# A change to a kernel

A Trainium2 kernel in raw Bass. Each change is traced through the code before it is run; then its result is given, and at the end why.

## The inputs

From the reference program:

~~~python
D_MODEL = 2048
BATCH = 1
SEQ = 512
DEPTH = 1
DEC_BATCH = 8
DEC_SEQ = 1
PAST_LEN = 1024
PAGE_SIZE = 128
MIX_WIDTH = D_MODEL
C_CONV = MIX_WIDTH // 2
N_HEADS = 8
HEAD_DIM = (MIX_WIDTH - C_CONV) // N_HEADS
ATTN_W = N_HEADS * HEAD_DIM
CONV_W = 31
N_IDX_HEADS = 16
D_IDX = 64
TOPK_MAX = 256
D_FF = 4 * D_MODEL
ROPE_THETA = 10000.0
EPS = 1e-6
Q_BLOCK = 128
IN_SPLITS = (C_CONV, 2 * C_CONV, 2 * C_CONV + ATTN_W, 2 * C_CONV + 2 * ATTN_W,
             2 * C_CONV + 3 * ATTN_W, 2 * C_CONV + 3 * ATTN_W + N_IDX_HEADS * D_IDX,
             2 * C_CONV + 3 * ATTN_W + N_IDX_HEADS * D_IDX + D_IDX)
D_IN = 2 * C_CONV + 3 * ATTN_W + N_IDX_HEADS * D_IDX + D_IDX + N_IDX_HEADS
kernel_name = 'hymba_conformer_dsa_step'
F32 = jnp.float32
_drawn_inputs = setup_inputs
def setup_inputs(seed: int = 0) -> dict:
    key = jax.random.key(seed)
    ks = iter(jax.random.split(key, 32))
    def nrm(shape, scale):
        return jax.random.normal(next(ks), shape, F32) * scale
    n_pages = PAST_LEN // PAGE_SIZE
    n_used = DEC_BATCH * n_pages
    n_pool = n_used + n_used // 4
    x_prompt = nrm((BATCH, SEQ, D_MODEL), 1.0)
    x_sample = nrm((DEC_BATCH, DEC_SEQ, D_MODEL), 1.0)
    cache_k = nrm((DEPTH, n_pool, PAGE_SIZE, N_HEADS, HEAD_DIM), 1.0)
    cache_v = nrm((DEPTH, n_pool, PAGE_SIZE, N_HEADS, HEAD_DIM), 1.0)
    cache_kidx = nrm((DEPTH, n_pool, PAGE_SIZE, D_IDX), 1.0)
    state_conv = nrm((DEPTH, DEC_BATCH, CONV_W - 1, C_CONV), 0.5)
    page_table = jax.random.permutation(next(ks), n_pool)[:n_used].reshape(DEC_BATCH, n_pages).astype(jnp.int32)
    c_prompt = nrm((BATCH, D_MODEL), 1.0)
    c_sample = nrm((DEC_BATCH, D_MODEL), 1.0)
    return {
        'x_prompt': x_prompt,
        'x_sample': x_sample,
        'cache_k': cache_k,
        'cache_v': cache_v,
        'cache_kidx': cache_kidx,
        'state_conv': state_conv,
        'page_table': page_table,
        'c_prompt': c_prompt,
        'c_sample': c_sample,
        'norm1_g': 1.0 + nrm((DEPTH, D_MODEL), 0.02),
        'w_ada': nrm((DEPTH, D_MODEL, 6 * D_MODEL), D_MODEL ** -0.5),
        'b_ada': nrm((DEPTH, 6 * D_MODEL), 0.02),
        'w_in': nrm((DEPTH, D_MODEL, D_IN), D_MODEL ** -0.5),
        'conv_w': nrm((DEPTH, CONV_W, C_CONV), CONV_W ** -0.5),
        'conv_b': nrm((DEPTH, C_CONV), 0.02),
        'conv_ln_g': 1.0 + nrm((DEPTH, C_CONV), 0.02),
        'conv_ln_b': nrm((DEPTH, C_CONV), 0.02),
        'w_out': nrm((DEPTH, MIX_WIDTH, D_MODEL), MIX_WIDTH ** -0.5),
        'norm2_g': 1.0 + nrm((DEPTH, D_MODEL), 0.02),
        'w_ff1': nrm((DEPTH, D_MODEL, D_FF), D_MODEL ** -0.5),
        'w_ff2': nrm((DEPTH, D_FF, D_MODEL), D_FF ** -0.5),
        'final_g': 1.0 + nrm((D_MODEL,), 0.02),
    }
def setup_inputs(seed=0):
    import zlib
    import numpy as np
    out = dict(_drawn_inputs(seed))
    spreads = {}
    factors = {'norm1_g': 2.83,
     'conv_b': 5.823,
     'conv_ln_g': 22.468,
     'conv_ln_b': 57.193,
     'norm2_g': 9.889,
     'final_g': 21.907}
    for name, (base, spread) in spreads.items():
        noise = np.random.default_rng([zlib.crc32(name.encode()), seed]).standard_normal(out[name].shape)
        drawn = base * np.exp(spread * noise) if base else spread * noise
        out[name] = __import__('jax').numpy.asarray(drawn.astype(out[name].dtype))
    for name, factor in factors.items():
        out[name] = (out[name] * factor).astype(out[name].dtype)
    return out
~~~

## The kernel

This version passes the check below. Parts that the changes do not touch are left out, as marked.

~~~python
import concourse.bass as bass
from concourse import mybir
F32 = mybir.dt.float32
F32R = mybir.dt.float32r
U32 = mybir.dt.uint32
I32 = mybir.dt.int32
ACT = mybir.ActivationFunctionType
ALU = mybir.AluOpType
AX = mybir.AxisListType.X
ds = bass.ds
P = 128
D = 2048
KT = D // P
NP = 512
NS = 8
N = NP + NS
NH = N // 2
QT = NP // P
# ... lines 19 to 21 left out
HI = 16
DI = 64
# ... lines 24 to 35 left out
FUTURE = -1.0e38
TAKEN_BELOW = -2.0e38
MASKED = -1.0e30
SCALE = 128.0 ** -0.5
UPT = 4
# ... lines 41 to 47 stand in the diff
U_ALL = U_FF + BLOCKS * U_BLOCK
MISC_COL = 6224 - P
MISC_SKIP = P - DI - HI
ADA_FIRST = 15
ADA_OUT = KT // 2 - 1
ADA_GAP = 24 - ADA_FIRST - ADA_OUT
def build(nc, a, o):
    def at(name, shape, dt, offset):
        return nc.alloc_sbuf_tensor_at(name, shape, dt, offset=offset)
# ... lines 57 to 61 left out
    def region(start):
        here = [start]
        def put(name, shape, dt=F32):
            t = at(name, shape, dt, here[0])
# ... lines 66 to 72 left out
    a_hi = keep("a_hi", [P, KT, N], F32R)
    a_lo = keep("a_lo", [P, KT, N], F32R)
# ... lines 75 to 79 left out
    ones = keep("ones", [P, P])
# ... lines 81 to 86 left out
    X = keep.here[0]
# ... lines 88 to 104 left out
    xT = sx("xT", [P, KT, N])
    stat = region(sx.here[0])
    rstd = stat("rstd", [P, N])
    sq = stat("sq", [P, 2, N])
    cwrow = at("cwrow", [W, C], F32, stat.here[0])
    t1 = stat("t1", [P, 2, N])
    prow = at("prow", [1, NS * PAGES], I32, stat.here[0])
    hs = stat("hs", [P, KT, NS])
    arow = stat("arow", [18, 512])
    csil = at("csil", [9, D], F32, XT)
    m0 = region(X)
    q = m0("q", [P, H, N])
    k = m0("k", [P, H, N])
    conv = m0("conv", [P, CT, N])
    qiw = [at("qiw0", [P, HI // 2, NP - P], F32R, X), at("qiw1", [P, HI // 2, NP - P], F32R, X + 2 * 16640)]
    qid = at("qid", [P, HI // 2, NS], F32, X + 12288)
    sc = m0("sc", [P, 1280])
    wtok = m0("wtok", [P, QT, HI])
# ... lines 123 to 127 left out
    sm = at("sm", [H, TOPS + 1], F32, m0.here[0])
    sidx = m0("sidx", [NS, TOPS + 8])
    pq = m0("pq", [P, HI, NS])
    e0 = region(m0.here[0])
    iu = at("iu", [NS, 2, TOPS], U32, e0.here[0])
    rope = e0("rope", [P, 4, N])
    sw = e0("sw", [P, 2, N])
    kv = e0("kv", [P, 2, N])
    kiT = e0("kiT", [DI, N])
    ki_hi = e0("ki_hi", [P, NP], F32R)
    ki_lo = e0("ki_lo", [P, NP], F32R)
    wiT = e0("wiT", [HI, N])
    kvst = at("kvst", [P, 2, QT * P], F32, X + 2 * 16640)
    kvsts = at("kvsts", [NS, 2, P], F32, X + 2 * 16640 + 4096)
# ... lines 142 to 147 stand in the diff
    qisb = e0("qisb", [P, 2, HI])
    wib = e0("wib", [HI, NS])
    caus = e0("caus", [P, P])
    onehot = e0("onehot", [HI, NS, NS])
    ptab = e0("ptab", [NS, PAGES], I32)
    ptf = e0("ptf", [NS, PAGES])
    i8 = e0("i8", [NS, 2, 8], U32)
    wis8 = e0("wis8", [NS, HI])
    nw = e0("nw", [NS, HI * NS])
# ... lines 157 to 159 left out
    vh = l0("vh", [P, QT, P])
    pr = l0("pr", [P, 1280])
    qh = l0("qh", [P, N])
# ... lines 163 to 165 left out
    ua = l0("ua", [P, N])
    sg = l0("sg", [P, N])
    ust = at("ust", [P, NS, W], F32, l0.here[0])
# ... lines 169 to 180 left out
    adl = at("adl", [P, 2, 4 * 512], F32, X + 16640)
    adl_hi = at("adl_hi", [P, 2, 4 * 512], F32R, X)
    adl_lo = at("adl_lo", [P, 2, 4 * 512], F32R, X + 2 * 16640)
    b_hi = at("b_hi", [P, FB, N], F32R, X)
# ... lines 185 to 190 left out
    ps = nc.alloc_psum_tensor("ps", [P, 8, 512], F32)
# ... lines 192 to 199 left out
    free_dve, free_act = sem("free_dve"), sem("free_act")
# ... lines 201 to 206 left out
    ada_hi_done, ada_lo_done, ada_used, ada_row, ada_tr, mod_done = (
        sem("ada_hi_done"), sem("ada_lo_done"), sem("ada_used"), sem("ada_row"), sem("ada_tr"), sem("mod_done"))
    sq_done, sq_summed, var_mm, var_done, std_done, rstd_done = (
        sem("sq_done"), sem("sq_summed"), sem("var_mm"), sem("var_done"), sem("std_done"), sem("rstd_done"))
    t1_done, nhi_done, nlo_done, gain_done = sem("t1_done"), sem("nhi_done"), sem("nlo_done"), sem("gain_done")
    hs_done, hs_hi, spilled, reloaded = sem("hs_done"), sem("hs_hi"), sem("spilled"), sem("reloaded")
    swapped, wi_ready, qi_hi_done, qi_lo_done, ki_hi_done, ki_lo_done = (
        sem("swapped"), sem("wi_ready"), sem("qi_hi_done"), sem("qi_lo_done"), sem("ki_hi_done"), sem("ki_lo_done"))
    mt_tr, mt_dve, mt_act, kidx_stored = sem("mt_tr"), sem("mt_dve"), sem("mt_act"), sem("kidx_stored")
    isc_done, isc_relu, isc_added = sem("isc_done"), sem("isc_relu"), sem("isc_added")
    qis_set, pq_done, nw_mm, nw_done, kraw_in = (
        sem("qis_set"), sem("pq_done"), sem("nw_mm"), sem("nw_done"), sem("kraw_in"))
# ... lines 219 to 240 left out
    def loop(eng, n, body, first=1, last=0):
        for i in range(min(first, n)):
            body(i)
        if n - first - last == 1:
            body(first)
        elif n - first - last > 1:
            with eng.Fori(first, n - last) as i:
                body(i)
        for i in range(max(n - last, first), n):
            body(i)
# ... lines 251 to 254 left out
    def two(t):
        return t.rearrange("p (h n) -> p h n", h=2)
# ... lines 257 to 271 left out
    with nc.Block() as block:
        @block.sync
        def _(sp):
# ... lines 275 to 286 left out
            for t in range(QT):
# ... lines 288 to 297 left out
            loop(sp, ADA_FIRST, load_ada)
# ... lines 299 to 303 left out
            def in_tile(T, col):
                load(T, lambda uu: w_in[:, uu, :, ds(col, P)])
            def ada_pair(c, e, n):
                for g in range(2):
                    if isinstance(n, int) and n == 0:
                        pass
                    elif isinstance(n, int) and n > 2 * ADA_OUT:
                        sp.wait_ge(ada_used, 4 * ADA_FIRST + 2 * (n - 1) + g + 1)
                    else:
# ... lines 313 to 320 stand in the diff
                sp.dma_start(rope[:, i, :], a[name]).then_inc(const_in, 16)
# ... lines 322 to 329 stand in the diff
                in_tile(T_CONV + 2 * j + 1, C + j * P)
            conv_tiles(0)
            def conv_loop(j):
                last = isinstance(j, int) and j == CT - 1
                if last:
                    load(T_OUT, lambda uu: w_out[:, (uu + 2) % 4, :, 0:P])
                else:
                    in_tile(T_CONV + 2 * j + 2, (j + 1) * P)
# ... lines 338 to 347 left out
                if last:
                    load(T_OUT + 1, lambda uu: w_out[:, (uu + 2) % 4, :, P:2 * P])
                else:
                    in_tile(T_CONV + 2 * j + 3, C + (j + 1) * P)
            loop(sp, CT, conv_loop, last=1)
            sp.wait_ge(s_mm, H)
            ada_pair(ADA_FIRST, 0, 0)
# ... lines 355 to 360 left out
            def out_tiles(i):
                for e in range(2):
                    load(T_OUT + 2 + 2 * i + e, lambda uu: w_out[:, (uu + 2) % 4, :, ds((2 + 2 * i + e) * P, P)],
                         waits=(0, 2, None, 3))
                    if not isinstance(i, int) or i > 0:
                        ada_pair(ADA_FIRST + i + e - 1, 1 - e, 2 * i + e - 1)
# ... lines 367 to 386 left out
        def _(pool):
            def split_lo(G, gp):
                for uu in range(4):
                    pool.wait_ge(hi_done, 4 * G + uu + 1)
                    nc.gpsimd.tensor_tensor(w_lo[:, 4 * gp + uu, :, :].rearrange("p k m -> p (k m)"), raw[:, uu, :],
                                            w_hi[:, 4 * gp + uu, :, :].rearrange("p k m -> p (k m)").bitcast(F32),
                                            ALU.subtract).then_inc(lo_done, 1)
# ... lines 394 to 396 left out
            nc.gpsimd.memset(ones[:], 1.0).then_inc(ones_set, 1)
# ... lines 398 to 443 left out
        def _(act):
            def copy(out, in_):
                return nc.scalar.activation(out, in_, ACT.Copy)
            def split_hi(G, gp, which=range(4)):
                for uu in which:
                    act.wait_ge(raw_landed[uu], 16 * (G + 1))
                    if not isinstance(G, int) or G >= 2:
                        act.wait_ge(split_used, 4 * G + uu - 7)
                    copy(w_hi[:, 4 * gp + uu, :, :].rearrange("p k m -> p (k m)"), raw[:, uu, :]).then_inc(hi_done, 1)
# ... lines 453 to 466 left out
            def hs_split(n):
                act.wait_ge(hs_done, n)
                copy(a_hi[:, :, NP:N], hs[:]).then_inc(hs_hi, 1)
# ... lines 470 to 503 left out
            loop(act, ADA_FIRST // 2 - 3, lambda i: ada_chunks(3 + i), first=0)
            ada_high(ADA_FIRST - 1)
            ada_rows(ADA_FIRST - 2, 1)
            split_hi(0, 0)
            ada_rows(ADA_FIRST - 1, 0)
            split_hi(1, 1)
            act.dma_start(xspill, xT[:].rearrange("p f n -> p (f n)")).then_inc(spilled, 16)
            act.wait_ge(ada_used, 4 * ADA_FIRST)
            hs_split(1)
            norm_hi(0, 0)
            def swap(T, tp, step):
                act.wait_ge(split_used, 4 * (T + 1))
                if not isinstance(T, int) or T >= 2:
                    act.wait_ge(free_dve, T - 1)
                for p0 in range(0, P, 2 * step):
# ... lines 519 to 537 stand in the diff
            split_hi(T_MISC + 2, 0)
# ... lines 539 to 577 stand in the diff
                if not isinstance(n, int) or n >= 2:
                    act.wait_ge(kv_stored[slot], 16 * (n - slot))
                copy(kvst[:, slot, :], ps[:, 4, :])
                copy(kvsts[:, slot, :], ps[0:NS, 5, 0:P]).then_inc(kv_staged, 1)
                act.wait_ge(kv_staged, n + 1)
# ... lines 583 to 585 left out
            def k_body(i):
                for e in range(2):
                    n = 2 * i + e
                    T, tp = T_K + n, (T_K + e) % 2
                    if not (isinstance(i, int) and n == 0):
                        kv_flush(n - 1, 1 - e, kv_out[0], kvs_out[0], n - 1)
                    swap(T, tp, 64)
                    split_hi(T + 2, tp)
                    act.wait_ge(free_dve, T + 1)
                    copy(pick(k, n), kv[:, tp, :]).then_inc(k_copied, 1)
            loop(act, 4, k_body)
            def v_body(i):
                for e in range(2):
                    n = 2 * i + e
                    T, tp = T_V + n, (T_V + e) % 2
# ... lines 601 to 606 left out
                    copy(two(kv[:, tp, :]), pair(tp))
                    copy(vs[:, ds(n, 1), :].rearrange("p a n -> p (a n)"),
                         pair(tp)[:, 1, NH - NS:NH]).then_inc(free_act, 1)
                    split_hi(T + 2, tp)
            loop(act, 4, v_body)
# ... lines 612 to 628 left out
            def conv_body(j):
# ... lines 630 to 651 left out
                copy(two(ua[:]), pair(pa)).then_inc(free_act, 1)
# ... lines 653 to 669 left out
                nc.scalar.activation(two(sg[:]), pair(1 - pa), ACT.Sigmoid).then_inc(free_act, 1)
# ... lines 671 to 686 left out
            for h in range(H):
                copy(a_hi[:, CT + h, :], q[:, h, :]).then_inc(mhi, 1)
# ... lines 689 to 693 left out
            for c in range(CT):
# ... lines 695 to 701 left out
                if c >= 1:
                    act.wait_ge(mix_done, c)
                    copy(a_hi[:, c - 1, :], conv[:, c - 1, :]).then_inc(mhi, 1)
            act.wait_ge(mix_done, CT)
            copy(a_hi[:, CT - 1, :], conv[:, CT - 1, :]).then_inc(mhi, 1)
            def ada_beside(i, e):
                for g in range(2):
                    act.wait_ge(adl_landed[g], 16 * (2 * i + e - 1))
                    act.wait_ge(ada_used, 4 * (ADA_FIRST + i - 1) + 2 * e + g - 1)
# ... lines 711 to 746 left out
            act.dma_start(grow[:], a["final_g"].rearrange("(a n) -> a n", a=1).broadcast_to([P, D])).then_inc(g_in, 16)
# ... lines 748 to 761 left out
            act.wait_ge(spilled, 16)
        @block.vector
        def _(dve):
# ... lines 765 to 772 left out
            V.tensor_tensor(cT[:, :, 9:18], c_ps, cT[:, :, 0:9].bitcast(F32), ALU.subtract).then_inc(c_ready, 1)
# ... lines 774 to 784 left out
            dve.wait_ge(x_tr, 4 * QT + 1)
            V.tensor_copy(xT[:, :, NP:N], ps[:, 4, 0:KT * NS].rearrange("p (f n) -> p f n", f=KT)).then_inc(x_copied_dve, 1)
            def inv_std(n, width):
                dve.wait_ge(sq_summed, (KT, KT + CT, 2 * KT + CT)[n - 1])
                V.tensor_scalar(two(t1[:, 1, :]), ps[:, 6:8, 0:NH], 1.0 / width, EPS, ALU.mult, ALU.add).then_inc(var_done, 1)
# ... lines 790 to 796 left out
                V.scalar_tensor_tensor(rstd[:], sq[:, 0, :], 1.5, rstd[:], ALU.add, ALU.mult).then_inc(rstd_done, 1)
# ... lines 798 to 805 left out
            def mods(c, bank):
# ... lines 807 to 810 left out
                V.tensor_tensor(mod[:, ds(4 * c, 4), :], mod[:, ds(4 * c, 4), :], parts[:, :, 9:18], ALU.add).then_inc(mod_done, 1)
# ... lines 812 to 837 left out
            def normed(n, shift, between=None):
                V.tensor_tensor(hs[:], xT[:, :, NP:N], rstd[:, NP:N].unsqueeze(1).broadcast_to([P, KT, NS]), ALU.mult)
# ... lines 840 to 842 left out
                V.tensor_tensor(hs[:], hs[:], mod[:, shift:shift + KT, 1:9], ALU.add).then_inc(hs_done, 1)
                dve.drain()
                def scaled(f):
                    if f >= 2:
                        dve.wait_ge(nlo_done, (KT + 1) * n + f)
# ... lines 848 to 851 left out
                def low(f):
                    dve.wait_ge(nhi_done, KT * n + f + 1)
                    V.scalar_tensor_tensor(a_lo[:, f, 0:NP], t1[:, f % 2, 0:NP], mod[:, shift + f, 0:1],
                                           a_hi[:, f, 0:NP].bitcast(F32), ALU.add, ALU.subtract).then_inc(nlo_done, 1)
# ... lines 856 to 859 left out
                V.tensor_tensor(a_lo[:, :, NP:N], hs[:], a_hi[:, :, NP:N].bitcast(F32), ALU.subtract).then_inc(nlo_done, 1)
# ... lines 861 to 864 left out
            dve.wait_ge(ada_used, 4 * ADA_FIRST)
            normed(0, 0, lambda: (mods(ADA_FIRST - 2, 3), mods(ADA_FIRST - 1, 2)))
            add_bias(32, 4 * ADA_FIRST)
            def rotate(T, tp, cos, out):
                dve.wait_ge(swapped, T + 1)
                V.tensor_tensor(two(kv[:, tp, :]), pair(tp), two(rope[:, cos, :]), ALU.mult)
                V.tensor_tensor(sw[:, tp, :], sw[:, tp, :], rope[:, cos + 1, :], ALU.mult)
# ... lines 872 to 895 stand in the diff
            dve.drain()
            V.tensor_tensor(kiT[:], kv[0:DI, 0, :], sw[0:DI, 0, :], ALU.add).then_inc(free_dve, 1)
# ... lines 898 to 917 stand in the diff
            dve.drain()
# ... lines 919 to 942 stand in the diff
                dve.drain()
                for t in range(1, QT):
                    s_t = sc[:, off[t]:off[t] + (t + 1) * P]
                    V.match_replace(s_t, m8[:, t, :], s_t, TAKEN)
                dve.drain()
            def q_body(i):
                for e in range(2):
                    b = 2 * i + e
                    T, tp = T_Q + b, (T_Q + e) % 2
                    rotate(T, tp, 0, pick(q, b))
                    dve.wait_ge(ssum, b + 1)
                    if isinstance(i, int) and b == 0:
                        V.tensor_copy(ssc[:, 0:512], ps[0:NS, 6, :])
                        V.tensor_copy(ssc[:, 512:1024], ps[0:NS, 7, :]).then_inc(sadd, 1)
                    else:
# ... lines 958 to 966 stand in the diff
                dve.drain()
                V.max_index(i8[:, 0, :], m8[0:NS, 0, :], ssc[:, 0:NK])
                dve.drain()
                V.match_replace(ssc[:, 0:NK], m8[0:NS, 0, :], ssc[:, 0:NK], TAKEN)
                V.tensor_copy(sidx[:, ds(r * 8, 8)], i8[:, 0, :])
                dve.drain()
            def k_body(i):
                for e in range(2):
                    n = 2 * i + e
                    T, tp = T_K + n, (T_K + e) % 2
# ... lines 977 to 979 left out
                    rotate(T, tp, 0, kv[:, tp, :])
                    top_rows(2 * n)
                    top_rows(2 * n + 1)
            loop(dve, 4, k_body)
            loop(dve, 16, lambda r: top_rows(16 + r), first=0)
# ... lines 985 to 991 left out
            V.scalar_tensor_tensor(fi[:, 1, :], fi[:, 0, :], -float(PAGE), sidx[:, 0:TOPS], ALU.mult, ALU.add)
            V.tensor_scalar(fi[:, 2, :], sidx[:, 0:TOPS], float(PAST), None, ALU.is_ge)
            for page in range(PAGES):
                V.tensor_scalar(fi[:, 3, :], fi[:, 0, :], float(page), ptf[:, page:page + 1], ALU.is_equal, ALU.mult)
                dve.drain()
                V.scalar_tensor_tensor(fi[:, 1, :], fi[:, 3, :], float(PAGE), fi[:, 1, :], ALU.mult, ALU.add)
# ... lines 998 to 1000 left out
            V.tensor_tensor(pq[:, 0:H, :], q[:, :, NP:N], k[:, :, NP:N], ALU.mult).then_inc(idx_ready, 1)
# ... lines 1002 to 1006 left out
            V.scalar_tensor_tensor(snew[:], ps[0:H, 6, 32:40], SCALE, snew[:], ALU.mult, ALU.add).then_inc(snew_ready, 1)
# ... lines 1008 to 1065 left out
            def conv_body(j):
# ... lines 1067 to 1092 left out
                dve.wait_ge(free_act, T_CONV - T_V + 2 * j + 2)
                V.tensor_tensor(u[:, W - 1:W - 1 + NP], ua[:, 0:NP], sg[:, 0:NP], ALU.mult)
                V.tensor_tensor(us[:, :, W - 1], ua[:, NP:N], sg[:, NP:N], ALU.mult).then_inc(u_ready, 1)
# ... lines 1096 to 1107 left out
            for c in range(CT):
                V.tensor_tensor(conv[:, c, :], conv[:, c, :], t1[:, 0, :], ALU.subtract).then_inc(csub, 1)
            inv_std(2, C)
            def c_low(c):
                dve.wait_ge(mhi, H + c + 1)
                V.tensor_tensor(a_lo[:, c, :], conv[:, c, :], a_hi[:, c, :].bitcast(F32), ALU.subtract).then_inc(mlo, 1)
# ... lines 1114 to 1119 left out
            def residual(units, m, gate, tp):
# ... lines 1121 to 1127 left out
                V.tensor_tensor(hs[:, tp, :], acc_p[:, 1, NP - NH:NH], gs, ALU.mult).then_inc(free_dve, 1)
                dve.drain()
                V.tensor_tensor(xm[:, NP:N], xm[:, NP:N], hs[:, tp, :], ALU.add).then_inc(x_updated, 1)
# ... lines 1131 to 1158 left out
            def up(b, i):
                for e in range(2):
# ... lines 1161 to 1165 left out
                    V.tensor_tensor(two(t1[:, e, :]), two(sq[:, e, :]), pair(tp), ALU.mult).then_inc(hb_done, 1)
                    dve.wait_ge(bhi, b * FB + n + 1)
                    V.tensor_tensor(pick(b_lo, n), t1[:, e, :], pick(b_hi, n).bitcast(F32), ALU.subtract).then_inc(blo, 1)
# ... lines 1169 to 1177 left out
            for t in range(QT + 1):
                n = P if t < QT else NS
                dve.wait_ge(f_sum, t + 1)
                V.tensor_scalar(fstat[0:n, t, 1:2], fstat[0:n, t, 0:1], 1.0 / D, EPS, ALU.mult, ALU.add).then_inc(f_var, 1)
# ... lines 1182 to 1195 left out
        def _(pe):
            mm, tr = nc.tensor.matmul, nc.tensor.transpose
            def transpose(out, in_):
                n = in_.shape[0]
                return tr(out, in_, ident[0:n, 0:n])
# ... lines 1201 to 1249 left out
            def ada_chunks(i, count=2):
                for e in range(count):
# ... lines 1252 to 1259 left out
                    if not isinstance(i, int) or c > 2:
                        pe.wait_ge(mod_done, c - 2)
                    if not isinstance(i, int) or c > 0:
                        mod_tr(c - 1, 3 - e)
            def ada_beside(i, e):
                if e == 0:
                    pe.wait_ge(ada_row, ADA_FIRST + i - 1)
                for g in range(2):
                    pe.wait_ge(ada_lo_done, 4 * (ADA_FIRST + i - 1) + 2 * e + g + 1)
                    ada_group(4, 8 * e + 4 * g, adl_hi[:, g, :], adl_lo[:, g, :])
            def late_tr(c):
                pe.wait_ge(mod_done, c)
# ... lines 1272 to 1287 left out
            loop(pe, ADA_FIRST // 2 - 3, lambda i: ada_chunks(3 + i), first=0)
            ada_chunks(ADA_FIRST // 2, 1)
            pe.wait_ge(mod_done, ADA_FIRST - 2)
            mod_tr(ADA_FIRST - 1, 2)
            def halves(T, tp, gp, uu, kk, kt, x_hi, x_lo, start, stop, skip=0):
                whi, wlo = w_hi[:, 4 * gp + uu, kk, skip:P], w_lo[:, 4 * gp + uu, kk, skip:P]
                out = [ps[0:P - skip, 2 * tp + h, 0:NH] for h in range(2)]
                for w, x, first, end in ((whi, x_hi, start, False), (whi, x_lo, False, False), (wlo, x_hi, False, stop)):
                    for h in range(2):
                        last = mm(out[h], w, x[:, kt, h * NH:(h + 1) * NH], start=first, stop=end)
                return last
            def tile(T, tp, G, gp, free, mid=None, ada_part=None, skip=0, k0=0):
                if free is not None:
                    pe.wait_ge(*free)
                mids = mid if isinstance(mid, dict) else {2: mid}
                for uu in range(4):
                    if mids.get(uu) is not None:
                        mids[uu]()
                    if uu == 3 and ada_part is not None:
                        ada_part()
                    pe.wait_ge(lo_done, 4 * G + uu + 1)
                    for kk in range(4):
                        n = 4 * uu + kk
# ... lines 1311 to 1317 stand in the diff
                for n in range(n0, n1):
                    if n % 4 == 0:
                        pe.wait_ge(lo_done, 4 * (T + 1) + n // 4 + 1)
                    ready((n + k0) % KT)
                    for t in range(2):
                        pair_product(T, t, n, n % 4, k0)
            def two_tiles_end(T, ready, between=None, k0=0):
                if between is not None:
                    between(T)
                    between(T + 1)
                pe.wait_ge(lo_done, 4 * (T + 1) + 4)
                for t in range(2):
                    for n in range(KT - KU, KT):
                        if t == 0:
                            ready((n + k0) % KT)
                        last = pair_product(T, t, n, n % 4, k0)
                    last.then_inc(split_used, 4)
            def normed_ready(n):
# ... lines 1336 to 1373 stand in the diff
                    T, tp = T_Q + b, (T_Q + e) % 2
                    first = isinstance(i, int) and b == 0
# ... lines 1376 to 1382 stand in the diff
                        mm(ps[0:HI, 6, 0:HI], qisb[:, e, :], ident[:, 0:HI], start=True, stop=True)
                        for c in range(2):
# ... lines 1385 to 1395 stand in the diff
                pe.wait_ge(*ready)
                if not isinstance(n, int) or n >= 1:
                    pe.wait_ge(kv_staged, n)
                for t in range(QT):
                    transpose(ps[:, 4, t * P:(t + 1) * P], kv[:, slot_tp, t * P:(t + 1) * P])
                transpose(ps[0:NS, 5, 0:P], kv[:, slot_tp, NP:N]).then_inc(kv_tr, 1)
            def k_body(i):
                for e in range(2):
                    n = 2 * i + e
                    T, tp = T_K + n, (T_K + e) % 2
                    first = isinstance(i, int) and n == 0
                    tile(T, tp, T, tp, (free_dve, T - 1),
                         mid=None if first else lambda: kv_transposes(n - 1, 1 - tp, (free_dve, T)))
            loop(pe, 4, k_body)
            def v_body(i):
                for e in range(2):
                    n = 2 * i + e
                    T, tp = T_V + n, (T_V + e) % 2
                    if isinstance(i, int):
                        free = (free_dve, T - 1)
                        ready = (free_dve, T_V) if n == 0 else (free_act, n)
                    else:
                        free, ready = (free_act, n - 1), (free_act, n)
                    tile(T, tp, T, tp, free, mid=lambda: kv_transposes(8 + n - 1, 1 - tp, ready))
            loop(pe, 4, v_body)
            p_at = [0, 512, 896, 1152]
            def broadcast_q(jj):
# ... lines 1423 to 1426 left out
                for h in range(H):
                    last = mm(ps[:, 4 + h // 4, h % 4 * P:(h % 4 + 1) * P], qsb[:, h:h + 1].broadcast_to([P, P]), ident[:],
# ... lines 1429 to 1454 left out
            def row_output(jj):
# ... lines 1456 to 1463 left out
                mm(ps[:, 6, 304:312], ones[0:H, :], dg[:], start=True, stop=True).then_inc(pvs_mm, 1)
# ... lines 1465 to 1469 left out
            def conv_body(j):
# ... lines 1471 to 1474 left out
                else:
                    tile(Ta, pa, Ta, pa, (free_act, Ta - 1 - T_V),
                         mid={1: lambda: broadcast_q(j - 1), 2: lambda: weighted_v(j - 1)})
# ... lines 1478 to 1497 left out
                tile(Ta + 1, 1 - pa, Ta + 1, 1 - pa, (free_act, Ta - T_V),
                     mid=None if first else {2: lambda: row_weights(j - 1), 3: lambda: row_output(j - 1)})
# ... lines 1500 to 1628 left out
def constants():
# ... lines 1630 to 1632 left out
    for name, width in (("", P), ("i", DI)):
        half = width // 2
# ... lines 1635 to 1659 left out
~~~

## The check

Each version is built for the chip and then run in the instruction-level simulator with its race detector on. The run must end, and the outputs must be finite and agree with the reference within bounds. A version can fail by a data race, a semaphore race, a deadlock, NaN or inf, wrong values, a read of memory that it has not written, or a refusal by the build. The simulator fills memory that was never written with NaN and refuses most reads of bytes that still belong to an earlier tile.

## Change 1, to the kernel above

~~~diff
--- before.py
+++ after.py
@@ -41,7 +41,7 @@
 KU = 4
 RAW = 4
 SPLIT = 8
-T_QI, T_MISC, T_Q, T_K, T_V, T_CONV, T_OUT, T_FF = 0, 8, 9, 17, 25, 33, 49, 65
+T_MISC, T_QI, T_Q, T_K, T_V, T_CONV, T_OUT, T_FF = 0, 1, 9, 17, 25, 33, 49, 65
 U_FF = T_FF * UPT
 U_BLOCK = FB * UPT + KT * 2
 T_BLOCK = FB + KT
@@ -142,6 +142,7 @@
     kio = e0("kio", [P, QT * DI + DI])
     fi = at("fi", [NS, 4, TOPS], F32, e0.here[0])
     rs = e0("rs", [P, 2, 512])
+    rsd = at("rsd", [HI, 2, 512], F32, X + 2 * 16640 + 12288)
     ssc = e0("ssc", [NS, NK + 7])
     wisel = e0("wisel", [HI, NS, NS])
     qis = e0("qis", [DI, HI, NS])
@@ -313,8 +314,8 @@
                         sp.wait_ge(ada_lo_done, 4 * ADA_FIRST + 2 * (n - 1) + g + 1)
                     sp.dma_start(adl[:, g, :].rearrange("p (k n) -> p k n", k=4), w_ada[:, 2 * e + g, :, ds(c * 512, 512)]
                                  ).then_inc(adl_landed[g], 16)
-            in_tile(0, 5120)
-            in_tile(1, 5120 + P)
+            in_tile(T_MISC, MISC_COL)
+            in_tile(T_QI, 5120)
             sp.wait_ge(spilled, 16)
             sp.wait_ge(nlo_done, KT + 1)
             for i, name in enumerate(("const_cos", "const_sin", "const_icos", "const_isin")):
@@ -322,8 +323,7 @@
             sp.dma_start(caus[:], a["const_future"]).then_inc(const_in, 16)
             sp.dma_start(onehot[:], a["const_onehot"]).then_inc(const_in, 16)
             sp.dma_start(ptab[:], a["page_table"]).then_inc(const_in, 16)
-            loop(sp, 6, lambda i: in_tile(T_QI + 2 + i, 5120 + (2 + i) * P), first=0)
-            in_tile(T_MISC, MISC_COL)
+            loop(sp, 7, lambda i: in_tile(T_QI + 1 + i, 5120 + (1 + i) * P), first=0)
             loop(sp, 24, lambda i: in_tile(T_Q + i, 2048 + i * P), first=0)
             def conv_tiles(j):
                 in_tile(T_CONV + 2 * j, j * P)
@@ -519,19 +519,9 @@
                     copy(two(sw[p0:p0 + step, tp, :]), pair(tp)[p0 + step:p0 + 2 * step])
                     last = copy(two(sw[p0 + step:p0 + 2 * step, tp, :]), pair(tp)[p0:p0 + step])
                 last.then_inc(swapped, 1)
-            def qi_body(i):
-                for e in range(2):
-                    if isinstance(i, int) and i == 0:
-                        act.wait_ge(spilled, 16)
-                        act.wait_ge(nlo_done, KT + 1)
-                    swap(2 * i + e, e, 32)
-                    split_hi(2 * i + e + 2, e)
-                    act.wait_ge(free_dve, 2 * i + e + 1)
-                    copy(qiw[e][0:DI, ds(2 * i, 1), :].rearrange("p a n -> p (a n)"), kv[0:DI, e, P:NP])
-                    copy(qiw[e][DI:P, ds(2 * i + 1, 1), :].rearrange("p a n -> p (a n)"), kv[DI:P, e, P:NP]).then_inc(qi_hi_done, 1)
-            loop(act, 4, qi_body)
             act.wait_ge(split_used, 4 * (T_MISC + 1))
-            act.wait_ge(free_dve, T_MISC - 1)
+            act.wait_ge(spilled, 16)
+            act.wait_ge(nlo_done, KT + 1)
             copy(two(wiT[:]), pair(T_MISC)[DI:DI + HI]).then_inc(wi_ready, 1)
             copy(two(sw[0:32, 0, :]), pair(T_MISC)[32:64])
             copy(two(sw[32:64, 0, :]), pair(T_MISC)[0:32]).then_inc(swapped, 1)
@@ -539,39 +529,53 @@
             act.wait_ge(free_dve, T_MISC + 1)
             copy(ki_hi[0:DI, :], kiT[:, 0:NP])
             copy(ki_hi[DI:P, :], kiT[:, 0:NP]).then_inc(ki_hi_done, 1)
-            copy(qis[:].rearrange("p (m e) b -> p m e b", e=2)[:, :, 0, :], qid[0:DI, :, :])
-            copy(qis[:].rearrange("p (m e) b -> p m e b", e=2)[:, :, 1, :], qid[DI:P, :, :]).then_inc(qis_set, 1)
-            act.wait_ge(mt_tr, 1)
-            copy(kio[:, 0:QT * DI], ps[:, 6, 0:QT * DI])
-            copy(kio[0:NS, QT * DI:], ps[0:NS, 7, 0:DI]).then_inc(mt_act, 1)
-            act.wait_ge(mt_act, 1)
-            act.dma_start(o["kidx_prompt"].rearrange("l b (t p) d -> p (l b t) d", p=P),
-                          kio[:, 0:QT * DI].rearrange("p (t d) -> p t d", d=DI)).then_inc(kidx_stored, 16)
-            act.dma_start(o["kidx_sample"].rearrange("l b s d -> (l b s) d"), kio[0:NS, QT * DI:]).then_inc(kidx_stored, 16)
-            for n in range(3 * HI):
-                act.wait_ge(isc_done, n + 1)
-                if n >= 2:
-                    act.wait_ge(isc_added, n - 1)
-                w = (n % 3 + 2) * P
-                nc.scalar.activation(rs[:, n % 2, 0:w], ps[:, 4 + n % 4, 0:w], ACT.Relu, scale=DI ** -0.5).then_inc(isc_relu, 1)
+            def index_relu(m):
+                for n in range(6 * m, 6 * m + 6):
+                    act.wait_ge(isc_done, n + 1)
+                    if n >= 2:
+                        act.wait_ge(isc_added, n - 1)
+                    w = (n % 3 + 2) * P
+                    nc.scalar.activation(rs[:, n % 2, 0:w], ps[:, 4 + n % 2, 0:w], ACT.Relu, scale=DI ** -0.5).then_inc(isc_relu, 1)
+            for m in range(HI // 2):
+                T, tp, e = T_QI + m, (T_QI + m) % 2, m % 2
+                swap(T, tp, 32)
+                if m == 1:
+                    act.wait_ge(mt_tr, 1)
+                    copy(kio[:, 0:QT * DI], ps[:, 6, 0:QT * DI])
+                    copy(kio[0:NS, QT * DI:], ps[0:NS, 7, 0:DI]).then_inc(mt_act, 1)
+                    act.wait_ge(mt_act, 1)
+                    act.dma_start(o["kidx_prompt"].rearrange("l b (t p) d -> p (l b t) d", p=P),
+                                  kio[:, 0:QT * DI].rearrange("p (t d) -> p t d", d=DI)).then_inc(kidx_stored, 16)
+                    act.dma_start(o["kidx_sample"].rearrange("l b s d -> (l b s) d"), kio[0:NS, QT * DI:]).then_inc(kidx_stored, 16)
+                split_hi(T + 2, tp)
+                act.wait_ge(free_dve, T + 1)
+                copy(qiw[e][0:DI, m // 2 * 2, :], kv[0:DI, tp, P:NP])
+                copy(qiw[e][DI:P, m // 2 * 2 + 1, :], kv[DI:P, tp, P:NP]).then_inc(qi_hi_done, 1)
+                if m == HI // 2 - 1:
+                    act.wait_ge(qi_lo_done, HI // 2)
+                    copy(qis[:].rearrange("p (m e) b -> p m e b", e=2)[:, :, 0, :], qid[0:DI, :, :])
+                    copy(qis[:].rearrange("p (m e) b -> p m e b", e=2)[:, :, 1, :], qid[DI:P, :, :]).then_inc(qis_set, 1)
+                if m >= 1:
+                    index_relu(m - 1)
             def q_body(i):
                 for e in range(2):
                     b = 2 * i + e
                     T, tp = T_Q + b, (T_Q + e) % 2
                     if isinstance(i, int) and b == 0:
-                        act.wait_ge(isc_added, 3 * HI)
-                        act.wait_ge(nw_done, 1)
-                        act.wait_ge(kidx_stored, 32)
+                        act.wait_ge(pq_done, 1)
                     else:
                         act.wait_ge(ssum, b)
                     copy(qisb[e * DI:(e + 1) * DI, e, :], qis[:, :, ds(b, 1)].rearrange("p h a -> p (h a)"))
                     copy(wib[:], wisel[:, ds(b, 1), :].rearrange("p a n -> p (a n)")).then_inc(qisb_set, 1)
                     act.wait_ge(sdots, b + 1)
                     for c in range(2):
-                        last = nc.scalar.activation(rs[0:HI, c, :], ps[0:HI, 6 + c, :], ACT.Relu, scale=DI ** -0.5)
+                        last = nc.scalar.activation(rsd[:, c, :], ps[0:HI, 6 + c, :], ACT.Relu, scale=DI ** -0.5)
                     last.then_inc(srelu, 1)
                     swap(T, tp, 64)
                     split_hi(T + 2, tp)
+                    if isinstance(i, int) and b == 0:
+                        index_relu(HI // 2 - 1)
+                        act.wait_ge(kidx_stored, 32)
             loop(act, 4, q_body)
             def kv_flush(n, slot, out, out_s, h):
                 act.wait_ge(kv_tr, n + 1)
@@ -872,24 +876,6 @@
                 dve.drain()
                 V.tensor_tensor(out, kv[:, tp, :], sw[:, tp, :], ALU.add).then_inc(free_dve, 1)
             dve.wait_ge(const_in, 112)
-            def qi_low(i, e):
-                dve.wait_ge(qi_hi_done, 2 * i + e + 1)
-                for half in range(2):
-                    top, other = slice(half * DI, half * DI + DI), slice(DI - half * DI, P - half * DI)
-                    w = qiw[e][:, ds(2 * i + half, 1), :]
-                    V.tensor_tensor(w[other].rearrange("p a n -> p (a n)"), kv[top, e, P:NP],
-                                    w[top].rearrange("p a n -> p (a n)").bitcast(F32), ALU.subtract)
-                V.tensor_copy(qid[:, ds(2 * i + e, 1), :].rearrange("p a n -> p (a n)"), kv[:, e, NP:N]).then_inc(qi_lo_done, 1)
-                dve.drain()
-            def qi_body(i):
-                for e in range(2):
-                    rotate(2 * i + e, e, 2, kv[:, e, :])
-                    if e:
-                        qi_low(i, 0)
-                    elif not isinstance(i, int) or i > 0:
-                        qi_low(i - 1, 1)
-            loop(dve, 4, qi_body)
-            qi_low(3, 1)
             dve.wait_ge(swapped, T_MISC + 1)
             V.tensor_tensor(two(kv[0:DI, 0, :]), pair(T_MISC)[0:DI], two(rope[0:DI, 2, :]), ALU.mult)
             V.tensor_tensor(sw[0:DI, 0, :], sw[0:DI, 0, :], rope[0:DI, 3, :], ALU.mult)
@@ -898,20 +884,48 @@
             dve.wait_ge(ki_hi_done, 1)
             V.tensor_tensor(ki_lo[0:DI, :], kiT[:, 0:NP], ki_hi[0:DI, :].bitcast(F32), ALU.subtract)
             V.tensor_tensor(ki_lo[DI:P, :], kiT[:, 0:NP], ki_hi[0:DI, :].bitcast(F32), ALU.subtract).then_inc(ki_lo_done, 1)
-            dve.wait_ge(qis_set, 1)
-            V.tensor_tensor(pq[0:DI, :, :], qis[:], kiT[0:DI, NP:N].unsqueeze(1).broadcast_to([DI, HI, NS]), ALU.mult
-                            ).then_inc(pq_done, 1)
             V.memset(qisb[DI:P, 0, :], 0.0)
             V.memset(qisb[0:DI, 1, :], 0.0)
             dve.wait_ge(wi_ready, 1)
             V.tensor_tensor(wisel[:], onehot[:], wiT[:, NP:N].unsqueeze(1).broadcast_to([HI, NS, NS]), ALU.mult)
             dve.drain()
             V.tensor_scalar(wisel[:], wisel[:], HI ** -0.5, None, ALU.mult)
-            dve.wait_ge(mt_tr, 1)
-            V.tensor_scalar(wtok[:], ps[:, 4, 0:QT * HI].rearrange("p (t h) -> p t h", t=QT), HI ** -0.5, None, ALU.mult)
-            V.tensor_scalar(wis8[:], ps[0:NS, 5, 0:HI], HI ** -0.5, None, ALU.mult).then_inc(mt_dve, 1)
+            off = [0, P, 3 * P, 6 * P]
+            def index_add(m):
+                for n in range(6 * m, 6 * m + 6):
+                    t, h = n % 3 + 1, n // 3
+                    w = (t + 1) * P
+                    dve.wait_ge(isc_relu, n + 1)
+                    s_t = sc[:, off[t]:off[t] + w]
+                    if h == 0:
+                        V.tensor_scalar(s_t, rs[:, n % 2, 0:w], wtok[:, t, h:h + 1], None, ALU.mult).then_inc(isc_added, 1)
+                    else:
+                        V.scalar_tensor_tensor(s_t, rs[:, n % 2, 0:w], wtok[:, t, h:h + 1], s_t, ALU.mult, ALU.add
+                                               ).then_inc(isc_added, 1)
+                    if t == 3:
+                        dve.drain()
+            for m in range(HI // 2):
+                T, tp = T_QI + m, (T_QI + m) % 2
+                rotate(T, tp, 2, kv[:, tp, :])
+                if m == 1:
+                    dve.wait_ge(mt_tr, 1)
+                    V.tensor_scalar(wtok[:], ps[:, 4, 0:QT * HI].rearrange("p (t h) -> p t h", t=QT), HI ** -0.5, None, ALU.mult)
+                    V.tensor_scalar(wis8[:], ps[0:NS, 5, 0:HI], HI ** -0.5, None, ALU.mult).then_inc(mt_dve, 1)
+                dve.wait_ge(qi_hi_done, m + 1)
+                for half in range(2):
+                    top, other = slice(half * DI, half * DI + DI), slice(DI - half * DI, P - half * DI)
+                    w = qiw[m % 2][:, m // 2 * 2 + half, :]
+                    V.tensor_tensor(w[other], kv[top, tp, P:NP], w[top].bitcast(F32), ALU.subtract)
+                V.tensor_copy(qid[:, m, :], kv[:, tp, NP:N]).then_inc(qi_lo_done, 1)
+                dve.drain()
+                if m == HI // 2 - 1:
+                    dve.wait_ge(qis_set, 1)
+                    V.tensor_tensor(pq[0:DI, :, :], qis[:], kiT[0:DI, NP:N].unsqueeze(1).broadcast_to([DI, HI, NS]), ALU.mult
+                                    ).then_inc(pq_done, 1)
+                if m >= 1:
+                    index_add(m - 1)
             dve.wait_ge(nw_mm, 1)
-            V.tensor_scalar(nw[:], ps[0:NS, 5, 0:HI * NS], DI ** -0.5, 0.0, ALU.mult, ALU.max).then_inc(nw_done, 1)
+            V.tensor_scalar(nw[:], ps[0:NS, 6, 0:HI * NS], DI ** -0.5, 0.0, ALU.mult, ALU.max).then_inc(nw_done, 1)
             dve.drain()
             nw3 = nw[:].rearrange("p (h b) -> p h b", h=HI)
             V.tensor_tensor(nw3, nw3, wis8[:].unsqueeze(2).broadcast_to([NS, HI, NS]), ALU.mult)
@@ -919,24 +933,13 @@
             V.tensor_tensor(nw3, nw3, ident[0:NS, 0:NS].unsqueeze(1).broadcast_to([NS, HI, NS]), ALU.mult)
             dve.drain()
             V.tensor_reduce(ssc[:, PAST:NK], nw[:], AX, ALU.add)
-            off = [0, P, 3 * P, 6 * P]
-            for n in range(3 * HI):
-                t, h = n % 3 + 1, n // 3
-                w = (t + 1) * P
-                dve.wait_ge(isc_relu, n + 1)
-                s_t = sc[:, off[t]:off[t] + w]
-                if h == 0:
-                    V.tensor_scalar(s_t, rs[:, n % 2, 0:w], wtok[:, t, h:h + 1], None, ALU.mult).then_inc(isc_added, 1)
-                else:
-                    V.scalar_tensor_tensor(s_t, rs[:, n % 2, 0:w], wtok[:, t, h:h + 1], s_t, ALU.mult, ALU.add
-                                           ).then_inc(isc_added, 1)
-                if t == 3:
-                    dve.drain()
-            for t in range(1, QT):
-                diag = sc[:, off[t] + t * P:off[t] + (t + 1) * P]
-                V.tensor_tensor(diag, diag, caus[:], ALU.add)
-            V.tensor_scalar(sc[:, 0:P], caus[:], MASKED / FUTURE, None, ALU.mult)
-            dve.drain()
+            def index_done():
+                index_add(HI // 2 - 1)
+                for t in range(1, QT):
+                    diag = sc[:, off[t] + t * P:off[t] + (t + 1) * P]
+                    V.tensor_tensor(diag, diag, caus[:], ALU.add)
+                V.tensor_scalar(sc[:, 0:P], caus[:], MASKED / FUTURE, None, ALU.mult)
+                dve.drain()
             def top_prompt():
                 for t in range(1, QT):
                     V.max(m8[:, t, :], sc[:, off[t]:off[t] + (t + 1) * P])
@@ -958,9 +961,14 @@
                         V.tensor_tensor(ssc[:, 0:512], ssc[:, 0:512], ps[0:NS, 6, :], ALU.add)
                         V.tensor_tensor(ssc[:, 512:1024], ssc[:, 512:1024], ps[0:NS, 7, :], ALU.add).then_inc(sadd, 1)
                     dve.drain()
-                    top_prompt()
-                    top_prompt()
+                    if isinstance(i, int) and i == 0:
+                        if e == 0:
+                            index_done()
+                    else:
+                        for _ in range(3 - e):
+                            top_prompt()
             loop(dve, 4, q_body)
+            top_prompt()
             V.tensor_scalar(sc[:, P:], sc[:, P:], TAKEN_BELOW, MASKED, ALU.is_gt, ALU.mult)
             def top_rows(r):
                 V.max(m8[0:NS, 0, :], ssc[:, 0:NK])
@@ -1311,7 +1319,8 @@
                         last = halves(T, tp, gp, uu, kk, (n + k0) % KT, a_hi, a_lo, n == 0, n == KT - 1, skip)
                     last.then_inc(split_used, 1)
             def pair_product(T, t, n, kk, k0):
-                return halves(T + t, (T + t) % 2, (T + t) % 2, n // 4, kk, (n + k0) % KT, a_hi, a_lo, n == 0, n == KT - 1)
+                return halves(T + t, (T + t) % 2, (T + t) % 2, n // 4, kk, (n + k0) % KT, a_hi, a_lo, n == 0, n == KT - 1,
+                              MISC_SKIP if T + t == T_MISC else 0)
             def two_tiles_begin(T, frees, ready, n0=0, n1=KT - KU, k0=0):
                 for free in frees:
                     pe.wait_ge(*free)
@@ -1336,38 +1345,40 @@
                 def ready(kt):
                     pe.wait_ge(nlo_done, (KT + 1) * n + kt + 2)
                 return ready
-            def qi_body(i):
-                for e in range(2):
-                    T = 2 * i + e
-                    tile(T, e, T, e, (free_dve, T - 1))
-            two_tiles_begin(T_QI, [(mod_done, ADA_FIRST)], normed_ready(0))
-            two_tiles_end(T_QI, normed_ready(0))
-            with pe.Fori(1, 4) as i:
-                qi_body(i)
-            tile(T_MISC, 0, T_MISC, 0, (free_dve, T_MISC - 1), skip=MISC_SKIP)
-            pe.wait_ge(wi_ready, 1)
-            for t in range(QT):
-                transpose(ps[:, 4, t * HI:(t + 1) * HI], wiT[:, t * P:(t + 1) * P])
-            transpose(ps[0:NS, 5, 0:HI], wiT[:, NP:N])
-            pe.wait_ge(free_dve, T_MISC + 1)
-            for t in range(QT):
-                transpose(ps[:, 6, t * DI:(t + 1) * DI], kiT[0:DI, t * P:(t + 1) * P])
-            transpose(ps[0:NS, 7, 0:DI], kiT[0:DI, NP:N]).then_inc(mt_tr, 1)
-            pe.wait_ge(pq_done, 1)
-            pe.wait_ge(mt_dve, 1)
-            mm(ps[0:NS, 5, 0:HI * NS], ones[0:DI, 0:NS], pq[0:DI, :, :].rearrange("p h b -> p (h b)"), start=True, stop=True
-               ).then_inc(nw_mm, 1)
-            pe.wait_ge(ki_lo_done, 1)
-            pe.wait_ge(qi_lo_done, T_MISC)
-            pe.wait_ge(mt_act, 1)
-            pe.wait_ge(nw_done, 1)
-            for n in range(3 * HI):
-                t, h = n % 3 + 1, n // 3
-                if n >= 4:
-                    pe.wait_ge(isc_relu, n - 3)
-                w = qiw[h // 2 % 2][:, h // 4 * 2 + h % 2, (t - 1) * P:t * P]
-                mm(ps[:, 4 + n % 4, 0:(t + 1) * P], w, ki_hi[:, 0:(t + 1) * P], start=True, stop=False)
-                mm(ps[:, 4 + n % 4, 0:(t + 1) * P], w, ki_lo[:, 0:(t + 1) * P], start=False, stop=True).then_inc(isc_done, 1)
+            two_tiles_begin(T_MISC, [(mod_done, ADA_FIRST)], normed_ready(0))
+            two_tiles_end(T_MISC, normed_ready(0))
+            def misc_transposes():
+                pe.wait_ge(wi_ready, 1)
+                for t in range(QT):
+                    transpose(ps[:, 4, t * HI:(t + 1) * HI], wiT[:, t * P:(t + 1) * P])
+                transpose(ps[0:NS, 5, 0:HI], wiT[:, NP:N])
+                pe.wait_ge(free_dve, T_MISC + 1)
+                for t in range(QT):
+                    transpose(ps[:, 6, t * DI:(t + 1) * DI], kiT[0:DI, t * P:(t + 1) * P])
+                transpose(ps[0:NS, 7, 0:DI], kiT[0:DI, NP:N]).then_inc(mt_tr, 1)
+            def index_products(m, k):
+                if m == 0 and k == 0:
+                    pe.wait_ge(ki_lo_done, 1)
+                    pe.wait_ge(mt_act, 1)
+                    pe.wait_ge(mt_dve, 1)
+                pe.wait_ge(qi_lo_done, m + 1)
+                for n in (6 * m + k, 6 * m + k + 1):
+                    t, h = n % 3 + 1, n // 3
+                    if n >= 2:
+                        pe.wait_ge(isc_relu, n - 1)
+                    w = qiw[m % 2][:, m // 2 * 2 + h % 2, (t - 1) * P:t * P]
+                    mm(ps[:, 4 + n % 2, 0:(t + 1) * P], w, ki_hi[:, 0:(t + 1) * P], start=True, stop=False)
+                    mm(ps[:, 4 + n % 2, 0:(t + 1) * P], w, ki_lo[:, 0:(t + 1) * P], start=False, stop=True).then_inc(isc_done, 1)
+            def index_mids(m, two=lambda: None, three=lambda: None):
+                return {1: lambda: index_products(m, 0), 2: lambda: (index_products(m, 2), two()),
+                        3: lambda: (index_products(m, 4), three())}
+            for m in range(1, HI // 2):
+                T = T_QI + m
+                tile(T, T % 2, T, T % 2, (free_dve, T - 1), mid=misc_transposes if m == 1 else index_mids(m - 2))
+            def new_key():
+                pe.wait_ge(pq_done, 1)
+                mm(ps[0:NS, 6, 0:HI * NS], ones[0:DI, 0:NS], pq[0:DI, :, :].rearrange("p h b -> p (h b)"), start=True, stop=True
+                   ).then_inc(nw_mm, 1)
             def q_body(i):
                 for e in range(2):
                     b = 2 * i + e
@@ -1376,7 +1387,7 @@
                     def dots():
                         pe.wait_ge(ident_in, 16)
                         if first:
-                            pe.wait_ge(isc_relu, 3 * HI)
+                            pe.wait_ge(nw_done, 1)
                         pe.wait_ge(qisb_set, b + 1)
                         if not first:
                             pe.wait_ge(sadd, b)
@@ -1385,11 +1396,14 @@
                             last = mm(ps[0:HI, 6 + c, :], qisb[:, e, :],
                                       kisT[:, ds(i, 1), c * 512:(c + 1) * 512].rearrange("p a n -> p (a n)"), start=True, stop=True)
                         last.then_inc(sdots, 1)
-                    tile(T, tp, T, tp, (free_dve, T - 1), mid=dots)
+                    mid = dots
+                    if isinstance(i, int) and i == 0:
+                        mid = index_mids(7, two=dots) if e else index_mids(6, two=new_key, three=dots)
+                    tile(T, tp, T, tp, (free_dve, T - 1), mid=mid)
                     pe.wait_ge(ident_in, 16)
                     pe.wait_ge(srelu, b + 1)
                     for c in range(2):
-                        last = mm(ps[0:NS, 6 + c, :], wib[:], rs[0:HI, c, :], start=True, stop=True)
+                        last = mm(ps[0:NS, 6 + c, :], wib[:], rsd[:, c, :], start=True, stop=True)
                     last.then_inc(ssum, 1)
             loop(pe, 4, q_body)
             def kv_transposes(n, slot_tp, ready):
~~~

### Trace

1. Hunks in order.
 - Tile numbers: T_MISC 8 to 0, T_QI 0 to 1; T_Q and later unchanged.
 - New `rsd`, [16, 2, 512] F32 at X + 45568.
 - SP: loads misc, then QI tile 0, then seven QI tiles.
 - ACT: misc first; `index_relu(m)` in groups of six inside the QI loop; last group inside q_body b = 0; rsd replaces `rs[0:HI]`.
 - DVE: misc first; `index_add(m)` inside the QI loop; `index_done` in q_body b = 0; `nw` read from bank 6; `top_prompt` calls redistributed.
 - PE: skip in `pair_product`; index products as mids of tiles 3 to 10, in banks 4 and 5; `new_key` in tile 9; `dots` moved within tiles 9 and 10.

2. Are the weight tiles complete? SP loads T = 0 (misc), T = 1 (column 5120), then T = 2..8 with columns 5120 + 128..896. ACT splits 0 and 1 early, 2 by `split_hi(T_MISC + 2, 0)`, and T + 2 = 3..10 in the QI loop; q_body starts at 11. No gap.

3. Skip test: `T + t == T_MISC` holds for tile 0 only, giving 80 columns, the same rows (`[0:DI]`, `[DI:DI + HI]`) as before. Could T be a register value elsewhere? `pair_product` uses (T + t) % 2 as a buffer number, which this code keeps as Python numbers; other callers are partly left out.

4. Misc phase. ACT waits split_used 4, spilled 16 and nlo_done 17, so the waits removed with the old `qi_body` are restored ahead of the first writes of wiT and sw. DVE waits swapped 1, and its kiT add raises free_dve to 1. Tile 2 rewrites banks 0 and 1 after `(free_dve, 1)`; ACT's reads of that pair precede DVE's through swapped. Ordered.

5. free_dve counts: misc gives 1, rotate(T) gives T + 1, so T = 8 gives 9, as before. `swap(T)` for T = 2 waits free_dve 1, covering DVE's use of sw[0]. rotate(3) rewrites kv[1] after DVE's wait for qi_hi_done 1, which follows ACT's copies of tile 1. DVE's own read of kv after rotate sits behind qi_hi_done, and that needed free_dve T + 1, so the write has completed.

6. Memory. qiw[1] spans X+33280 to X+45568; rsd spans X+45568 to X+49664. kvst and kvsts end at X+38400. No overlap among the printed users in this phase. adl_lo overlaps rsd, but it is first used beside the out tiles, after rsd's last use. q[0] (bytes 0..2080) overlaps qiw[0] slots 0 and 1, read by products m = 0 in tile 3, long before rotate(9). Products m = 6 read bytes 9216..12288; q reaches them at b = 4. qid is copied to qis before q_body. rsd is written by ACT before srelu and only then read by PE.

7. Banks and rs. Product n waits isc_relu n - 1, so relu n - 2 has read bank 4 + n % 2. n = 0 and 1 wait mt_dve and mt_act, so wtok and wis8 have been read from banks 4 and 5, and kio from 6 and 7. relu n waits isc_added n - 1, freeing rs[n % 2]. Successive head adds into one s_t have a drain at t == 3.

8. Wait cycle, first groups. Tile 3, uu = 1 runs n = 0, 1 after qi_lo_done 1, mt_act and mt_dve; ACT reaches `mt_act` in m = 1 after tile 2. ACT then does `index_relu(0)`, DVE `index_add(0)`, and PE issues n = 2..5 in tile 3. Neither engine needs tile 3's end before finishing this group. Tile 8 with group 5 (n = 30..35) is the same.

9. Tile 9. uu = 1: n = 36, 37 wait relu 35, 36, supplied by `index_relu(5)`. uu = 2: n = 38, 39, then `new_key` waits pq_done. ACT in m = 7 waits qi_lo_done 8, sets qis and goes to `index_relu(6)`; DVE gives pq_done before `index_add(6)`. uu = 3: n = 40, 41, then dots waits nw_done 1 and qisb_set 1. All six products of group 6 are already issued, so DVE finishes group 6 and reaches nw, and ACT finishes group 6 and reaches the b = 0 copy that raises qisb_set to 1. Tile 9 ends; srelu 1 and ssum 1 follow.

10. Tile 10: does the same order hold? PE, b = 1, i = 0: `mid = index_mids(7, two=dots) if e else ...`. So uu = 1 issues n = 42, 43; uu = 2 is `(index_products(m, 2), two())`, which issues n = 44, 45 and then calls dots; uu = 3 would issue n = 46, 47. Here dots comes before the last two products, unlike tile 9.

11. dots for b = 1 has `pe.wait_ge(qisb_set, b + 1)`, value 2. Each ACT q_body pass adds one, so the second comes in ACT's b = 1 pass. Before that, the b = 0 pass ends with `index_relu(HI // 2 - 1)`, which is n = 42..47 with `act.wait_ge(isc_done, n + 1)`. At n = 42 and 43 it needs isc_done 43, 44 and isc_added 41, 42: available. At n = 44 and 45 it needs isc_done 45, 46 (issued in uu = 2) and isc_added 43, 44. DVE supplies these: rotate(9) has swapped 10, ssum is 1, and `index_done` runs `index_add(7)`. At n = 46 ACT needs isc_done 47.

12. Who gives isc_done 47? Only `index_products(7, 4)`, in uu = 3 of tile 10, behind dots on PE's in-order stream. PE waits for qisb_set 2, which is behind ACT's wait for isc_done 47. isc_done is raised once per product, so it stands at 46. DVE stands at isc_relu 47 in `index_add(7)`. Could the loop helper turn i = 0 into a register and take another branch? `loop` calls body(0) with a Python int first on each engine, so this branch is taken. The cycle is closed and does not depend on timing.

13. Remaining places. In `index_mids` the parameter `two` hides the rearranging helper only inside that function. top_prompt count: i = 0 none, i = 1..3 give 3 + 2 each, 15, plus one at the end, 16, as in 4 × 2 × 2. `rsd[:, c, :]` is a 16-partition SBUF matmul operand, legal.

14. Weighing: the printed orderings before tile 10 hold, and no operand looks illegal. The PE/ACT cycle in tile 10 is certain on every schedule. The forecast is that the kernel hangs there, with PE on qisb_set 2, ACT on isc_done 47 and DVE on isc_relu 47.

Verdict before the run: it deadlocks (chance of passing: 3 in 100).

### Result

The version deadlocked.

~~~text
DeadlockException: Deadlock detected!
simulate(): machine quiescent with 8 timeline(s) still parked — deadlock:
  Core 0: ACT waits for PE, PE waits for ACT.
  The program has branches, so an instruction said to be still to come may never run.
  Core 0: ACT is stuck at I-2193 (EventSemaphore, just before kernel.py:538): isc_done (Sem164) is 46 and must be >= 47. PE I-7287 (Matmult, kernel.py:1371) would add 1, but comes 30 instructions after I-7255, where PE is stuck; 1 more instruction would add to it.
  Core 0: PE is stuck at I-7255 (EventSemaphore, just before kernel.py:1394): qisb_set (Sem175) is 1 and must be >= 2. ACT I-2201 (Activation, kernel.py:446) would add 1, but comes 6 instructions after I-2193, where ACT is stuck; 2 more instructions would add to it.
  Core 0: DVE is stuck at I-4188 (TensorScalarPtr, kernel.py:903): isc_relu (Sem165) is 46 and must be >= 47. ACT I-2194 (Activation, kernel.py:538) would add 1, but comes 1 instruction after I-2193, where ACT is stuck; 1 more instruction would add to it.
  Core 0: PL is stuck at I-1333 (TensorTensor, kernel.py:391): hi_done (Sem110) is 48 and must be >= 49. ACT I-2211 (Activation, kernel.py:446) would add 1, but comes 13 instructions after I-2193, where ACT is stuck; 123 more instructions would add to it.
  Core 0: SP is stuck at I-12055 (FusedRegOps, just before kernel.py:304): lo_done (Sem111) is 48 and must be >= 49. PL I-1333 (TensorTensor, kernel.py:391) adds 1 on each pass of its loop, and PL is stuck in tha
~~~

## Trying a fix

Step 12 found this cycle. ACT's `isc_done` 46 of 47 is the increment from `index_products(7, 4)`, held behind PE's `dots`. PE's `qisb_set` 1 of 2 needs ACT's next pass. `two=dots` set it off; product 46 must be issued before PE waits.

~~~diff
--- before.py
+++ after.py
@@ -1399,5 +1399,5 @@
                     mid = dots
                     if isinstance(i, int) and i == 0:
-                        mid = index_mids(7, two=dots) if e else index_mids(6, two=new_key, three=dots)
+                        mid = index_mids(7, three=dots) if e else index_mids(6, two=new_key, three=dots)
                     tile(T, tp, T, tp, (free_dve, T - 1), mid=mid)
                     pe.wait_ge(ident_in, 16)
~~~

Products 46 and 47 now precede `dots`; they wait only for `isc_relu` 45 and 46. ACT can finish group 7 and raise `qisb_set` to 2, while DVE raises `sadd` to 1 before `index_done`. Banks 4 and 5 stay apart from the dots' banks 6 and 7, and no count or space changes. The remaining risk is a race or wrong value in code the hang never reached; the printed orderings make a pass likely. Chance of passing: 85 in 100.

The patched version passed the check.

The pass confirms that the cycle is gone and that the check finds no second fault behind it; the patched version was not run on a chip. The patch cures the fault and adds no wait. It gives up only the earlier place of `dots` in tile 10, slot 2. One clause of the forecast is too narrow: products 46 and 47 do not wait only for `isc_relu`, because `pe.wait_ge(qi_lo_done, m + 1)` asks for 8, already met there.

## Why change 1 failed

The rule comes from the code: each engine's stream meets its waits in order, and every instruction that would supply a missing count comes behind the wait at which its own engine is stuck. Before the change the lines were safe because all 48 products were issued ahead of the first Q tile, and `dots` waited for `isc_relu` at `3 * HI`. A chip would be harmed too: the Trainium skill's page on debugging hangs lists unsatisfiable semaphore waits as a cause of hangs.

The trace in hindsight. The forecast was right, and steps 10 to 12 decided it. Pool's stall also fits the recount, since tiles 0 to 11 give 12 × 4 splits. Step 3 rests partly on left-out callers of `pair_product`. The patched version, which keeps the rest of the change, settles the remaining doubts for the simulator only: the memory overlaps, the reuse of banks 4 and 5, and tile 9's order. The trace named no second fault, and none appeared.

To carry over. When producer work is spread over the mid slots of a tile, list what the consumer engine must finish before it can satisfy each wait placed in those slots. A wait must come after the last product that the consumer needs on its way there, here product 47 before `qisb_set` 2.
